# A change to a kernel

A Trainium2 kernel in raw Bass. Each change is traced through the code before it is run; then its result is given, and at the end why.

## The inputs

From the reference program:

~~~python
D_MODEL = 1024
BATCH = 1
SEQ = 256
DEPTH = 2
A_HEAD_DIM = 64
A_HEADS = D_MODEL // A_HEAD_DIM
DILATED_PAIRS = ((128, 1), (512, 4), (2048, 16))
DBLK = 128
MLA_HEADS = D_MODEL // 64
Q_RANK = 3 * D_MODEL // 8
KV_RANK = D_MODEL // 4
NOPE_DIM = 64
ROPE_DIM = 32
QK_DIM = NOPE_DIM + ROPE_DIM
V_DIM = 64
QBLK = 128
ROPE_THETA = 10000.0
N_EXPERTS = 64
N_GROUPS = 8
TOPK_GROUPS = 4
TOP_K = 6
EXPERT_DIM = D_MODEL // 4
SHARED_DIM = D_MODEL // 4
ROUTED_SCALE = 2.5
EXPERT_BLOCK = 256
NORM_EPS = 1e-6
kernel_name = 'yoco_dilated_mla_moe_adaln_block'
_drawn_inputs = setup_inputs
def setup_inputs(seed: int = 0) -> dict:
    key = jax.random.key(seed)
    ks = jax.random.split(key, 40)
    ctr = [0]
    def nxt():
        ctr[0] += 1
        return ks[ctr[0] - 1]
    f32 = jnp.float32
    D = D_MODEL
    n_a, n_b = _layer_split()
    def w(shape, fan_in, scale=1.0):
        return jax.random.normal(nxt(), shape, f32) * (scale * fan_in ** -0.5)
    def gain(shape):
        return 1.0 + 0.05 * jax.random.normal(nxt(), shape, f32)
    def small(shape, s):
        return s * jax.random.normal(nxt(), shape, f32)
    x = jax.random.normal(nxt(), (BATCH, SEQ, D), f32)
    c = jax.random.normal(nxt(), (BATCH, D), f32)
    pos = (jnp.arange(SEQ, dtype=jnp.int32)[None, :]
           + jax.random.randint(nxt(), (BATCH, 1), 0, 64, dtype=jnp.int32))
    return {
        'x': x, 'c': c, 'pos': pos,
        'ada_w': w((DEPTH, D, 6 * D), D, 0.5),
        'ada_b': small((DEPTH, 6 * D), 0.05),
        'norm1_g': gain((DEPTH, D)),
        'norm2_g': gain((DEPTH, D)),
        'a_w_qkv': w((n_a, D, 3 * A_HEADS * A_HEAD_DIM), D),
        'a_q_norm': gain((n_a, A_HEAD_DIM)),
        'a_k_norm': gain((n_a, A_HEAD_DIM)),
        'a_w_o': w((n_a, A_HEADS * A_HEAD_DIM, D), A_HEADS * A_HEAD_DIM),
        'kv_ada_w': w((D, 2 * D), D, 0.5),
        'kv_ada_b': small((2 * D,), 0.05),
        'kv_norm_g': gain((D,)),
        'kv_w_down': w((D, KV_RANK + ROPE_DIM), D),
        'kv_latent_norm': gain((KV_RANK,)),
        'kv_w_uk': w((KV_RANK, MLA_HEADS * NOPE_DIM), KV_RANK),
        'kv_w_uv': w((KV_RANK, MLA_HEADS * V_DIM), KV_RANK),
        'kv_k_norm': gain((QK_DIM,)),
        'b_w_dq': w((n_b, D, Q_RANK), D),
        'b_q_latent_norm': gain((n_b, Q_RANK)),
        'b_w_uq': w((n_b, Q_RANK, MLA_HEADS * QK_DIM), Q_RANK),
        'b_q_norm': gain((n_b, QK_DIM)),
        'b_w_o': w((n_b, MLA_HEADS * V_DIM, D), MLA_HEADS * V_DIM),
        'moe_w_router': w((DEPTH, D, N_EXPERTS), D),
        'moe_router_bias': small((DEPTH, N_EXPERTS), 0.01),
        'moe_w_gate_up': w((DEPTH, N_EXPERTS, D, 2 * EXPERT_DIM), D),
        'moe_w_down': w((DEPTH, N_EXPERTS, EXPERT_DIM, D), EXPERT_DIM),
        'moe_shared_gate_up': w((DEPTH, D, 2 * SHARED_DIM), D),
        'moe_shared_down': w((DEPTH, SHARED_DIM, D), SHARED_DIM),
    }
def setup_inputs(seed=0):
    import zlib
    import numpy as np
    out = dict(_drawn_inputs(seed))
    spreads = {}
    factors = {'kv_norm_g': 4.284,
     'kv_latent_norm': 3.358,
     'kv_k_norm': 5.584,
     'b_q_latent_norm': 4.97,
     'b_q_norm': 7.57}
    for name, (base, spread) in spreads.items():
        noise = np.random.default_rng([zlib.crc32(name.encode()), seed]).standard_normal(out[name].shape)
        drawn = base * np.exp(spread * noise) if base else spread * noise
        out[name] = __import__('jax').numpy.asarray(drawn.astype(out[name].dtype))
    for name, factor in factors.items():
        out[name] = (out[name] * factor).astype(out[name].dtype)
    return out
~~~

## The kernel

This version passes the check below. Parts that the changes do not touch are left out, as marked.

~~~python
from contextlib import ExitStack
import numpy as np
import concourse.bass as bass
from concourse import mybir
P = 128
F32 = mybir.dt.float32
F32R = mybir.dt.float32r
I32 = mybir.dt.int32
ALU = mybir.AluOpType
ACT = mybir.ActivationFunctionType
AX_X = mybir.AxisListType.X
N = 256
NT = N // P
D = 1024
KT = D // P
H = 16
HD = 64
QR = 384
KVR = 256
ROPE = 32
QK = HD + ROPE
QW = 4 * QK
E = 64
G = 8
TOPG = 4
TOPK = 6
FE = 256
ROUTED_SCALE = 2.5
THETA = 10000.0
EPS = 1e-6
C = 64
FIRST_ADA = 8
OVER = 24
ITEMS = E + OVER
ADA_COL = 256
MASKED = -1e30
PI = float(np.float32(3.1415925))
RING = 5
CH = 2048
SC = 3 * P
# ... lines 41 to 45 left out
NCONST = _at
# ... lines 47 to 52 left out
NROWS = _at
NROWS_B = NROWS - P
def constants():
    c = np.zeros((P, NCONST), np.float32)
    q = np.arange(P)[:, None]
    k = np.arange(P)[None, :]
    def put(name, value):
        c[:, CO[name][0]:CO[name][1]] = value
# ... lines 61 to 65 left out
    put("logcount", np.where((dist >= 0) & (seen > 0), np.log(np.maximum(seen, 1)), MASKED))
    put("causal", np.where(dist >= 0, 0.0, MASKED))
    put("slot1", np.arange(1, C + 1)[None, :])
    put("iota", np.arange(OVER)[None, :])
    put("inv", np.power(np.float32(THETA), -np.arange(ROPE // 2, dtype=np.float32) / (ROPE // 2))[None, :])
    put("row", q)
    put("eps", EPS)
    put("halfpi", np.pi / 2)
    return c
def build(nc: bass.Bass, t: dict, out: bass.AP):
    with ExitStack() as ctx:
        sems = {}
        def sem(name):
            if name not in sems:
                sems[name] = ctx.enter_context(nc.semaphore(name))
            return sems[name]
        def sb(name, shape, dt=F32, scope=ctx):
            return scope.enter_context(nc.sbuf_tensor(name, shape, dt))
        bank = [ctx.enter_context(nc.psum_tensor(f"bank{i}", [P, 512], F32)) for i in range(8)]
        x = sb("x", [P, NT, D])
        xn = sb("xn", [P, NT, D])
        hT = sb("hT", [P, KT, N])
        gate = sb("gate", [P, 2, D])
        ring = sb("ring", [P, RING, CH])
        w_gu = [sb(f"w_gu{u}", [P, KT, 2 * FE]) for u in range(2)]
        w_dn = [sb(f"w_dn{u}", [P, FE // P, D]) for u in range(2)]
        w_router = sb("w_router", [P, 2, KT, E])
        cst = sb("cst", [P, NCONST])
        vcol = sb("vcol", [P, NROWS])
        bias_row = sb("bias_row", [P, 2, E])
        ropeg = sb("ropeg", [P, 2, ROPE])
        pos_q = sb("pos_q", [P, NT], I32)
        pos_qf = sb("pos_qf", [P, NT])
        csilu = sb("csilu", [P, KT])
        ada_row = sb("ada_row", [P, 256])
        mod = sb("mod", [P, 2 * 48 + 16])
        amp = sb("amp", [P, 5, KT])
        qk_gain = sb("qk_gain", [P, 2])
        small = sb("small", [P, 64])
        eps_c = cst[:, CO["eps"][0]:CO["eps"][1]]
        def const(name, rows=P):
            return cst[0:rows, CO[name][0]:CO[name][1]]
        def col(name, i=0, n=1, rows=P):
            return vcol[0:rows, VR[name][0] + i:VR[name][0] + i + n]
        with ExitStack() as early:
            rows_a = sb("rows_a", [P, P], scope=early)
            rows_b = sb("rows_b", [P, P], scope=early)
            diag = sb("diag", [P, KT, P], scope=early)
            pos_k = sb("pos_k", [P, N], I32, scope=early)
            pos_kf = sb("pos_kf", [P, N], scope=early)
        with ExitStack() as att:
            qT = sb("qT", [P, H, N], scope=att)
            kT = sb("kT", [P, H, N], scope=att)
# ... lines 119 to 123 left out
            rsum = sb("rsum", [P, H, NT], scope=att)
            with ExitStack() as first:
                qkn = sb("qkn", [P, 3, NT * N], scope=first)
                sq = sb("sq", [P, 2, NT * N], scope=first)
                ssq = sb("ssq", [P, 8, 8], scope=first)
                srt = sb("srt", [P, 8, 8], scope=first)
                srs = sb("srs", [P, 8, 8], scope=first)
            with ExitStack() as heads:
                s_sb = sb("s_sb", [P, 4, SC], scope=heads)
                p_sb = sb("p_sb", [P, 4, SC], scope=heads)
                pT_sb = sb("pT_sb", [P, 4, SC], scope=heads)
            with ExitStack() as second:
                q_sb = sb("q_sb", [P, NT, H, QK], scope=second)
                k_sb = sb("k_sb", [P, NT, H, QK], scope=second)
                kpe = sb("kpe", [P, NT, ROPE], scope=second)
                flat_kT = kT[:, :, :].rearrange("p h n -> p (h n)")
                at = [0]
                def in_kT(*shape):
                    n = int(np.prod(shape))
                    v = flat_kT[:, at[0]:at[0] + n]
                    at[0] += n
                    names = "abcd"[:len(shape)]
                    return v.rearrange(f"p ({' '.join(names)}) -> p {' '.join(names)}", **dict(zip(names, shape)))
                lat_kv = in_kT(NT, KVR)
                lat_q = in_kT(NT, QR)
# ... lines 149 to 153 left out
            def hs_row(r):
                return hs_rs[:, r, :, :].rearrange("p t h -> p (t h)")
            hkvT = qT[:, 0:8, :]
        with ExitStack() as moe:
            h_tok = sb("h_tok", [P, NT, D], scope=moe)
            y_hi = sb("y_hi", [P, D], F32R, scope=moe)
# ... lines 160 to 163 left out
            selw = sb("selw", [P, NT, 2, C], scope=moe)
            xg = sb("xg", [P, KT, 2 * C], scope=moe)
            sg = sb("sg", [P, FE], scope=moe)
            hh = sb("hh", [P, FE], scope=moe)
            hhT = sb("hhT", [P, FE // P, 2 * C], scope=moe)
            sh_g = sb("sh_g", [P, FE // P, N], scope=moe)
            sh_h = sb("sh_h", [P, FE // P, N], scope=moe)
            slot_of = sb("slot_of", [P, NT, ITEMS + 2], scope=moe)
            w_of = sb("w_of", [P, NT, ITEMS + 2], scope=moe)
            score = sb("score", [P, NT, E], scope=moe)
            choice = sb("choice", [P, NT, E + 2], scope=moe)
            left = sb("left", [P, NT, E + 2], scope=moe)
            chosen = sb("chosen", [P, NT, E], scope=moe)
            gsort = sb("gsort", [P, NT, G, 8], scope=moe)
            gsc = sb("gsc", [P, NT, G + TOPG], scope=moe)
            gleft = sb("gleft", [P, NT, G + TOPG], scope=moe)
            gtop = sb("gtop", [P, NT, 8], scope=moe)
            gmask = sb("gmask", [P, NT, G], scope=moe)
            etop = sb("etop", [P, NT, 8], scope=moe)
            rden = sb("rden", [P, NT], scope=moe)
            rtT = sb("rtT", [E, 2, N], scope=moe)
            count = sb("count", [E, 4], scope=moe)
            flag = sb("flag", [E, 4], scope=moe)
            place = sb("place", [E, 4], scope=moe)
            onehot = sb("onehot", [E, 5, OVER], scope=moe)
            tab_f = sb("tab_f", [1, OVER + 1], scope=moe)
            tab_i = sb("tab_i", [1, OVER + 2], I32, scope=moe)
        junk = sb("junk", [P, D])
        def q_flat(ti):
            return q_sb[:, ti, :, :].rearrange("p h d -> p (h d)")
        def rows_loads():
            loads = []
            for name in ("ada_b", "norm1_g", "norm2_g", "kv_ada_b", "kv_norm_g", "c", "b_q_latent_norm", "kv_latent_norm"):
                r0, r1 = VR[name]
                src = t[name]
                if len(src.shape) == 2:
                    src = src.rearrange("l (k p) -> (l k) p", p=P)
                else:
                    src = src.rearrange("(k p) -> k p", p=P)
                tile, off = (rows_a, 0) if r0 < P else (rows_b, P)
                loads.append((tile[r0 - off:r1 - off, :], src))
            for name, n, reps in (("a_q_norm", HD, 2), ("a_k_norm", HD, 2), ("b_q_norm", QK, 1), ("kv_k_norm", QK, 1)):
                src = t[name] if len(t[name].shape) == 2 else t[name].rearrange("(a n) -> a n", a=1)
                r = VR[name][0] - P
                for rep in range(reps):
                    loads.append((rows_b[r:r + 1, rep * n:rep * n + n], src))
            return loads
        ROWS_IN = 16 * len(rows_loads())
        chunks = []
        def chunk(name, src, k, n):
            chunks.append((name, src, k, n))
        def by_rows(w):
            return w.rearrange("(k p) n -> p k n", p=P)
        def ada_chunk(n):
            src, j = (t["ada_w"][n // 24], n % 24) if n < 48 else (t["kv_ada_w"], n - 48)
            chunk(("ada", n), by_rows(src)[:, :, j * 256:(j + 1) * 256], KT, 256)
# ... lines 220 to 231 left out
        for l in range(2):
# ... lines 233 to 244 left out
            for j in range(4):
                chunk(("wo", l, j), wo[:, :, j * 256:(j + 1) * 256], KT, 256)
            sgu = by_rows(t["moe_shared_gate_up"][l])
            for j in range(2):
                chunk(("sgu", l, j), sgu[:, :, j * 256:(j + 1) * 256], KT, 256)
            chunk(("sdn", l, 0), by_rows(t["moe_shared_down"][l]), 2, D)
        number = {c[0]: i for i, c in enumerate(chunks)}
        def slot(name):
            i = number[name]
            _, _, k, n = chunks[i]
            return ring[:, i % RING, 0:k * n].rearrange("p (k n) -> p k n", k=k)
        def link(eng, ins):
            s = sem("chain_" + eng[0])
            eng[1] += 1
            ins.then_inc(s, 1)
            eng[2].wait_ge(s, eng[1])
        block = ctx.enter_context(nc.Block())
        @block.sync
        def _(sp):
            def load_chunks(names):
                for name in names:
                    i = number[name]
                    _, src, k, n = chunks[i]
                    if i >= RING:
                        sp.wait_ge(sem("chunk_used"), i - RING + 1)
                    sp.dma_start(slot(name), src).then_inc(sem(f"chunk_in{i % RING}"), 16)
            def expert_pair(l, i, e0, e1, first):
                for half in range(2):
                    if not first:
                        sp.wait_ge(sem(f"gu_done{l}"), 2 * i + half - 1)
                    for u, e in ((0, e0), (1, e1)):
                        ks = slice(half * KT // 2, (half + 1) * KT // 2)
                        sp.dma_start(w_gu[u][:, ks, :], gu_src[l](e)[:, ks, :]).then_inc(sem(f"gu_in{l}{half}"), 16)
                for u, e in ((0, e0), (1, e1)):
                    if not first:
                        sp.wait_ge(sem(f"down_done{l}"), 2 * i + u - 1)
                    sp.dma_start(w_dn[u][:, :, :], dn_src[l](e)).then_inc(sem(f"dn_in{l}{u}"), 16)
            gu_all = t["moe_w_gate_up"].rearrange("l e (k p) n -> l p e k n", p=P)
            dn_all = t["moe_w_down"].rearrange("l e (k p) n -> l p e k n", p=P)
            gu_src = [lambda e, l=l: gu_all[l][:, bass.ds(e, 1), :, :].rearrange("p e k n -> p (e k) n") for l in range(2)]
            dn_src = [lambda e, l=l: dn_all[l][:, bass.ds(e, 1), :, :].rearrange("p e k n -> p (e k) n") for l in range(2)]
            order = [c[0] for c in chunks]
            cut = [number[("sdn", 0, 0)] + 1, len(order)]
            done = 0
            for l in range(2):
                before_wo = number[("wo", l, 0)]
                if l == 0:
                    load_chunks(order[0:before_wo])
                    done = before_wo
                else:
                    sp.wait_ge(sem("x_new"), 2)
                expert_pair(l, 0, 0, 1, True)
                load_chunks(order[done:cut[l]])
                done = cut[l]
                if l == 0:
                    ahead = order[done:done + RING]
                with sp.Fori(1, E // 2) as i:
                    expert_pair(l, i, 2 * i, 2 * i + 1, False)
                sp.wait_ge(sem("table"), l + 1)
                trips = sp.value_load(tab_i[0:1, OVER:OVER + 1], min_val=E // 2, max_val=ITEMS // 2)
                with sp.If(trips > E // 2):
                    with sp.Fori(E // 2, trips) as i:
                        e0 = sp.value_load(tab_i[0:1, bass.ds(2 * i - E, 1)], min_val=0, max_val=E - 1)
                        e1 = sp.value_load(tab_i[0:1, bass.ds(2 * i - E + 1, 1)], min_val=0, max_val=E - 1)
                        expert_pair(l, i, e0, e1, False)
                if l == 0:
                    load_chunks(ahead)
                    done += RING
            sp.wait_ge(sem("x_new"), 4)
            sp.dma_start(out.rearrange("b (t p) d -> p (b t) d", p=P), x[:, :, :]).then_inc(sem("stored"), 16)
            sp.wait_ge(sem("stored"), 16)
        @block.tensor
        def _(pe):
            def use(name):
                i = number[name]
                pe.wait_ge(sem(f"chunk_in{i % RING}"), 16 * (i // RING + 1))
                return slot(name)
            def used(ins):
                ins.then_inc(sem("chunk_used"), 1)
            def mm(o, a, b, first, last):
                return nc.tensor.matmul(o, a, b, start=first, stop=last)
            def tr(o, a, rows=P):
                return nc.tensor.transpose(o, a, const("ident")[0:rows, 0:rows])
            def norm_transposes(n):
                pe.wait_ge(sem("xn_ready"), 2 * n + 2)
                for j in range(4):
                    for kk in range(2):
                        for ti in range(NT):
                            k = 2 * j + kk
                            last = tr(bank[j][:, kk * N + ti * P:kk * N + (ti + 1) * P], xn[:, ti, k * P:(k + 1) * P])
                    last.then_inc(sem("xT_ps"), 1)
                pe.wait_ge(sem("hT_dve"), 2 * (n + 1))
                pe.wait_ge(sem("hT_act"), 2 * (n + 1))
            ada_next = [0]
            def ada_columns():
                n = ada_next[0]
                pe.wait_ge(sem("row_sb"), n)
                for m in range(2):
                    c = ADA_COL + 2 * (n - 1) + m
                    last = mm(bank[7][:, c:c + 1], ada_row[:, m * P:(m + 1) * P], const("ones")[:, 0:1], True, True)
                return last
            def ada_step():
                if ada_next[0]:
                    ada_columns()
                w = use(("ada", ada_next[0]))
                for k in range(KT):
                    r = 32 * (k % 4)
                    last = mm(bank[7][r:r + 1, 0:256], csilu[:, k:k + 1], w[:, k, :], k < 4, k >= 4)
                used(last)
                ada_next[0] += 1
            def gates(l):
                for g in range(2):
                    pe.wait_ge(sem("diag"), 2 * l + g + 1)
                    for half in range(2):
                        b = bank[half]
                        mm(b[:, :], const("ones"), diag[:, 4 * half:4 * half + 4, :].rearrange("p k n -> p (k n)"), True, True)\
                            .then_inc(sem("gate_ps"), 1)
                    pe.wait_ge(sem("gate_sb"), 2 * (2 * l + g) + 2)
            def attention(l, q_of, k_of):
                heads, pairs = H * l, H // 2 * l
                def scores(g):
                    if g >= 2:
                        pe.wait_ge(sem("s_ready"), heads + 2 * g - 2)
                    for c0, c1, kn in ((0, P, P), (P, SC, N)):
                        for h in (2 * g, 2 * g + 1):
                            last = mm(bank[h % 4][:, c0:c1], q_of(h)[:, c0:c0 + P], k_of(h)[:, 0:kn], True, True)
                    last.then_inc(sem("s_ps"), 1)
                def p_transposes(h):
                    pe.wait_ge(sem("p_norm"), heads + h + 1)
                    if h >= 2:
                        pe.wait_ge(sem("pT_sb"), heads + h - 1)
                    for c in range(3):
                        last = tr(bank[4 + h % 2][:, c * P:(c + 1) * P], p_sb[:, h % 4, c * P:(c + 1) * P])
                    last.then_inc(sem("pT_ps"), 1)
                def values(g):
                    pe.wait_ge(sem("pT_sb"), heads + 2 * g + 2)
                    if g >= 1:
                        pe.wait_ge(sem("o_sb"), pairs + g)
                    for q, c, ti in ((0, 0, 0), (1, 1, 0), (1, 2, 1)):
                        for u, h in enumerate((2 * g, 2 * g + 1)):
                            last = mm(bank[6][u * HD:(u + 1) * HD, q * P:(q + 1) * P], v_sb[:, ti, h * HD:(h + 1) * HD],
                                      pT_sb[:, h % 4, c * P:(c + 1) * P], c < 2, c != 1)
                    last.then_inc(sem("o_ps"), 1)
# ... lines 388 to 402 left out
                for c in range(4):
                    w = use(("wo", l, c))
                    for ti in range(NT):
                        for k in range(KT):
                            last = mm(bank[4 + c][:, ti * N:(ti + 1) * N], hT[:, k, ti * P:(ti + 1) * P], w[:, k, :],
                                      k == 0, k == KT - 1)
                    used(last)
            def experts(l):
                for ti in range(NT):
                    for k in range(KT):
                        last = mm(bank[4][:, ti * E:(ti + 1) * E], hT[:, k, ti * P:(ti + 1) * P], w_router[:, l, k, :],
                                  k == 0, k == KT - 1)
                last.then_inc(sem("logits"), 1)
                for j in range(4):
                    ti, half = j // 2, j % 2
                    for k in range(4):
                        last = tr(bank[j][:, k * P:(k + 1) * P], hT[:, 4 * half + k, ti * P:(ti + 1) * P])
                    last.then_inc(sem("h_ps"), 1)
                def shared_gate_up(j):
                    w = use(("sgu", l, j))
                    for f in range(2):
                        for k in range(KT):
                            last = mm(bank[6 + j][:, f * N:(f + 1) * N], w[:, k, f * P:(f + 1) * P], hT[:, k, :],
                                      k == 0, k == KT - 1)
                    used(last)
                shared_gate_up(0)
                pe.wait_ge(sem("chosen"), l + 1)
                pe.wait_ge(sem("score"), l + 1)
                mm(bank[4][:, 0:E], const("tri"), chosen[:, 0, :], True, True)
                mm(bank[4][:, E:2 * E], const("ones"), chosen[:, 0, :], True, False)
                mm(bank[4][:, E:2 * E], const("tri"), chosen[:, 1, :], False, True).then_inc(sem("ranks"), 1)
                for ti in range(NT):
                    last = mm(bank[5][0:E, 0:1], chosen[:, ti, :], const("ones")[:, 0:1], ti == 0, ti == NT - 1)
                last.then_inc(sem("counts"), 1)
                shared_gate_up(1)
                pe.wait_ge(sem("flags"), l + 1)
                mm(bank[5][0:E, 4:7], const("tri")[0:E, 0:E], flag[:, 0:3], True, False)
                mm(bank[5][0:E, 5:7], const("ones")[0:E, 0:E], flag[:, 0:2], False, False)
                mm(bank[5][0:E, 6:7], const("ones")[0:E, 0:E], flag[:, 0:1], False, True)
                mm(bank[5][0:1, 8:9], flag[:, 3:4], const("ones")[0:E, 0:1], True, True).then_inc(sem("places"), 1)
                pe.wait_ge(sem("slots"), l + 1)
                pe.wait_ge(sem("sh_g"), l + 1)
# ... lines 445 to 449 left out
                pe.wait_ge(sem("sh_h"), l + 1)
                pe.wait_ge(sem("tabT"), l + 1)
                pe.wait_ge(sem("onehot"), l + 1)
                for ti in range(NT):
                    o = bank[7][:, ti * OVER:(ti + 1) * OVER]
                    for c in range(3):
                        mm(o, rtT[:, 0, ti * P:(ti + 1) * P], onehot[:, c, :], c == 0, False)
                    mm(o, const("ones")[0:E, :], onehot[:, 3, :], False, True)
                for ti in range(NT):
                    mm(bank[7][:, 64 + ti * OVER:64 + (ti + 1) * OVER], rtT[:, 1, ti * P:(ti + 1) * P], onehot[:, 4, :],
                       True, True)
                mm(bank[7][0:1, 128:128 + OVER], const("row")[0:E, :], onehot[:, 4, :], True, True)\
                    .then_inc(sem("over_ps"), 1)
                w = use(("sdn", l, 0))
                pe.wait_ge(sem("h_act"), 2 * l + 2)
                pe.wait_ge(sem("h_dve"), 2 * l + 2)
                for ti in range(NT):
                    for half in range(2):
                        for f in range(2):
                            last = nc.tensor.matmul(bank[2 * ti + half][:, :], sh_h[:, f, ti * P:(ti + 1) * P],
                                                    w[:, f, half * 512:(half + 1) * 512], start=f == 0, stop=False,
                                                    skip_group_check=True)
                used(last)
                pe.wait_ge(sem("table"), l + 1)
                def gate_up(p):
                    pe.wait_ge(sem(f"xg_ready{l}"), p + 1)
                    pe.wait_ge(sem(f"st_ready{l}"), p + 1)
                    for half in range(2):
                        pe.wait_ge(sem(f"gu_in{l}{half}"), 32 * p + 32)
                        for k in range(half * KT // 2, (half + 1) * KT // 2):
                            for u in range(2):
                                last = mm(bank[5][u * C:(u + 1) * C, :], xg[:, k, u * C:(u + 1) * C], w_gu[u][:, k, :],
                                          k == 0, k == KT - 1)
                        last.then_inc(sem(f"gu_done{l}"), 1)
                def scatter(count, stop):
                    pe.wait_ge(sem(f"y_act{l}"), 2 * count)
                    pe.wait_ge(sem(f"y_dve{l}"), count)
                    for ti in range(NT):
                        for half in range(2):
                            for y in (y_hi, y_lo):
                                last = nc.tensor.matmul(bank[2 * ti + half][:, :], st[:, ti * P:(ti + 1) * P],
                                                        y[:, half * 512:(half + 1) * 512], start=False,
                                                        stop=stop and y is y_lo, skip_group_check=True)
                    return last
                def gather(count):
                    pe.wait_ge(sem(f"sel_ready{l}"), count)
                    for k in range(KT):
                        b = bank[4 if k < 4 else 7]
                        for ti in range(NT):
                            last = mm(b[:, (k % 4) * P:(k % 4 + 1) * P], h_tok[:, ti, k * P:(k + 1) * P],
                                      sel[:, ti, :, :].rearrange("p u c -> p (u c)"), ti == 0, ti == NT - 1)
                    last.then_inc(sem(f"gath_done{l}"), 1)
                def middle(p):
                    pe.wait_ge(sem(f"hh_ready{l}"), p + 1)
                    for f in range(2):
                        last = tr(bank[6][:, f * P:(f + 1) * P], hh[:, f * P:(f + 1) * P])
                    last.then_inc(sem(f"hhT_done{l}"), 1)
                def weights_transposed(p):
                    pe.wait_ge(sem(f"selw_ready{l}"), p + 1)
                    for ti in range(NT):
                        last = tr(bank[5][:, ti * P:(ti + 1) * P], selw[:, ti, :, :].rearrange("p u c -> p (u c)"))
                    last.then_inc(sem(f"stT_done{l}"), 1)
                def down(p):
                    pe.wait_ge(sem(f"hhT_sb{l}"), p + 1)
                    for u in range(2):
                        pe.wait_ge(sem(f"dn_in{l}{u}"), 16 * p + 16)
                    for half in range(2):
                        if half == 1:
                            pe.wait_ge(sem(f"xg_ready{l}"), p + 2)
                        for f in range(2):
                            for u in range(2):
                                ins = mm(bank[6 + half][u * C:(u + 1) * C, :], hhT[:, f, u * C:(u + 1) * C],
                                         w_dn[u][:, f, half * 512:(half + 1) * 512], f == 0, f == 1)
                                if half == 1 and f == 1:
                                    ins.then_inc(sem(f"down_done{l}"), 1)
                gather(1)
                trips = pe.value_load(tab_i[0:1, OVER:OVER + 1], min_val=E // 2, max_val=ITEMS // 2)
                with pe.Fori(0, trips) as p:
                    gate_up(p)
                    scatter(p + 1, False)
                    middle(p)
                    gather(p + 2)
                    weights_transposed(p)
                    down(p)
                scatter(trips + 1, True).then_inc(sem("routed"), 1)
            pe.wait_ge(sem("rows_in"), ROWS_IN)
            pe.wait_ge(sem("const_in"), 16)
            tr(bank[7][:, 0:P], rows_a[:, :])
            nc.tensor.transpose(bank[7][:, P:NROWS], rows_b[0:NROWS_B, :], const("ident")[0:NROWS_B, 0:NROWS_B])\
                .then_inc(sem("vcol_ps"), 1)
            pe.wait_ge(sem("csilu"), 1)
            for n in range(FIRST_ADA):
                ada_step()
            ada_columns().then_inc(sem("ada_ps"), 1)
            norm_transposes(0)
            def qk_transposes(c):
                pe.wait_ge(sem("qkv_sb"), c + 1)
                if c >= 2:
                    pe.wait_ge(sem("qkT_sb"), c - 1)
                for b2 in range(2):
                    for ti in range(NT):
                        last = tr(bank[4 + c % 2][:, b2 * N + ti * P:b2 * N + (ti + 1) * P],
                                  qkn[:, c % 3, ti * N + b2 * P:ti * N + (b2 + 1) * P])
                last.then_inc(sem("qkT_ps"), 1)
            for c in range(12):
                w = use(("qkv", 0, c))
                if c >= 4:
                    pe.wait_ge(sem("qkv_sb"), c - 3)
                for ti in range(NT):
                    for k in range(KT):
                        last = mm(bank[c % 4][:, ti * N:(ti + 1) * N], hT[:, k, ti * P:(ti + 1) * P], w[:, k, :],
                                  k == 0, k == KT - 1)
                used(last)
# ... lines 563 to 567 left out
            pe.wait_ge(sem("qkT_sb"), 8)
            pair = lambda tt: (lambda h: tt[HD * (h % 2):HD * (h % 2) + HD, h // 2, :])
            attention(0, pair(qT), pair(kT))
            norm_transposes(1)
            experts(0)
            norm_transposes(2)
            for i, (name, b, n) in enumerate(((("kvd", 1, 0), 4, KVR), (("kvd", 1, 1), 5, ROPE), (("dq", 1, 0), 6, 256),
                                              (("dq", 1, 1), 7, QR - 256))):
                w = use(name)
                src = hkvT if name[0] == "kvd" else hT
                for ti in range(NT):
                    for k in range(KT):
                        last = mm(bank[b][:, ti * n:(ti + 1) * n], src[:, k, ti * P:(ti + 1) * P], w[:, k, :],
                                  k == 0, k == KT - 1)
                used(last)
# ... lines 583 to 587 left out
            def up(name, src, kn, n, banks):
                w = use(name)
                for ti in range(NT):
                    for half, b in enumerate(banks[ti]):
                        for k in range(kn):
                            last = mm(bank[b][:, 0:n], src[:, k, ti * P:(ti + 1) * P], w[:, k, half * n:(half + 1) * n],
                                      k == 0, k == kn - 1)
                used(last)
# ... lines 596 to 616 left out
            for g in range(8):
                pe.wait_ge(sem("qk_norm"), g // 2 + 2)
                for side, (src, b) in enumerate(((q_sb, 0), (k_sb, 2))):
                    if g >= 2:
                        pe.wait_ge(sem("mT_act" if side == 0 else "mT_dve"), g - 1)
# ... lines 622 to 634 left out
        def _(act):
            A = ["act", 0, act]
            def after(name):
                act.wait_ge(sem("chunk_used"), number[name] + 1)
            def copy(o, i, **kw):
                return nc.scalar.activation(o, i, ACT.Copy, **kw)
            act.dma_start(x[:, :, :], t["x"].rearrange("b (t p) d -> p (b t) d", p=P)).then_inc(sem("x_in"), 16)
            act.dma_start(cst[:, :], t["consts"]).then_inc(sem("const_in"), 16)
# ... lines 643 to 652 left out
            act.dma_start(pos_k[:, :], t["pos"].broadcast_to([P, N])).then_inc(sem("small_in"), 16)
            act.dma_start(pos_q[:, :], t["pos"].rearrange("b (t p) -> p (b t)", p=P), allow_slow_non_contiguous=True).then_inc(sem("small_in"), 16)
            act.wait_ge(sem("vcol"), 1)
            nc.scalar.activation(csilu[:, :], col("c", 0, 8), ACT.Silu).then_inc(sem("csilu"), 1)
            def ada_rows(n):
                after(("ada", n))
                copy(ada_row[:, :], bank[7][:, 0:256]).then_inc(sem("row_sb"), 1)
            def gates(l):
                for g in range(2):
                    if l == 1 and g == 0:
                        act.wait_ge(sem("x_new"), 2)
                    for half in range(2):
                        act.wait_ge(sem("gate_ps"), 2 * (2 * l + g) + half + 1)
                        copy(gate[:, g, half * 512:(half + 1) * 512], bank[half][:, :]).then_inc(sem("gate_sb"), 1)
            def norm(n, outs):
                if n == 0:
                    act.wait_ge(sem("x_in"), 16)
                else:
                    act.wait_ge(sem("x_new"), n)
                for ti in range(NT):
                    link(A, nc.scalar.activation(junk[:, :], x[:, ti, :], ACT.Square, accum_out=small[:, ti:ti + 1]))
# ... lines 674 to 684 left out
            def attention(l):
                heads, pairs = H * l, H // 2 * l
                for g in range(H // 2 + 3):
# ... lines 688 to 705 left out
                    if g >= 3:
                        act.wait_ge(sem("o_ps"), pairs + g - 2)
                        copy(hT[:, g - 3, :], bank[6][:, 0:N]).then_inc(sem("o_sb"), 1)
                gates(l)
            def experts(l):
# ... lines 711 to 719 left out
                def gathered(count):
                    act.wait_ge(sem(f"gath_done{l}"), count)
                    for b, k in ((7, 4), (4, 0)):
                        last = copy(xg[:, k:k + 4, :].rearrange("p k c -> p (k c)"), bank[b][:, :])
                    last.then_inc(sem(f"xg_ready{l}"), 1)
# ... lines 725 to 727 left out
                with act.Fori(0, trips) as p:
                    act.wait_ge(sem(f"gu_done{l}"), 2 * p + 2)
                    nc.scalar.activation(sg[:, :], bank[5][:, 0:FE], ACT.Silu).then_inc(sem(f"silu_done{l}"), 1)
                    gathered(p + 2)
                    act.wait_ge(sem(f"st_ready{l}"), p + 2)
                    act.wait_ge(sem(f"down_done{l}"), 2 * p + 2)
                    for half in range(2):
                        copy(y_hi[:, half * 512:(half + 1) * 512], bank[6 + half][:, :], scale=w_slot[:, :])\
# ... lines 736 to 797 left out
            def qk_root(n):
                act.wait_ge(sem("qk_ss"), n + 1)
                r = slice(0, 32) if n == 0 else slice(8 * n - 8, 8 * n)
                nc.scalar.activation(hs_row(3 if n == 0 else 2)[:, r], hs_row(1 if n == 0 else 0)[:, r], ACT.Sqrt, bias=eps_c,
                                     scale=1.0 / QK).then_inc(sem("qk_rt"), 1)
# ... lines 803 to 824 left out
        def _(dve):
            V = ["dve", 0, dve]
            v = nc.vector
            def after(name):
                dve.wait_ge(sem("chunk_used"), number[name] + 1)
            def flat(a):
                return a.rearrange("p a b -> p (a b)")
# ... lines 832 to 842 left out
            def modulation(biases, amps):
                for (b0, bn, bias) in biases:
                    last = v.tensor_tensor(mod[:, b0:b0 + bn], bank[7][:, ADA_COL + b0:ADA_COL + b0 + bn], bias, ALU.add)
                link(V, last)
                for a, s0, g in amps:
                    last = v.scalar_tensor_tensor(out=amp[:, a, :], in0=mod[:, s0:s0 + 8], scalar=1.0, in1=g, op0=ALU.add,
                                                  op1=ALU.mult)
                last.then_inc(sem("amp"), 1)
# ... lines 851 to 853 left out
            def gate_diagonal(l, g):
                s0 = 48 * l + (16 if g == 0 else 40)
                if 2 * l + g:
                    dve.wait_ge(sem("gate_ps"), 2 * (2 * l + g))
                v.tensor_tensor(diag[:, :, :], const("ident").unsqueeze(1).broadcast_to([P, KT, P]),
                                mod[:, s0:s0 + 8].unsqueeze(2).broadcast_to([P, KT, P]), ALU.mult)\
                    .then_inc(sem("diag"), 1)
# ... lines 861 to 874 left out
            def attention(l):
# ... lines 876 to 915 left out
                for c in range(4):
# ... lines 917 to 921 left out
                    ins = v.tensor_tensor(xs, xs, gj, ALU.add)
                ins.then_inc(sem("x_new"), 1)
                dve.wait_ge(sem("x_new"), 2 * l + 1)
            def experts(l):
                big = 1e30
# ... lines 927 to 978 left out
                def of_pair(table, p):
                    return table[:, :, bass.ds(2 * p, 2)].unsqueeze(3).broadcast_to([P, NT, 2, C])
                def select(p):
                    v.tensor_tensor(sel[:, :, :, :], slot1, of_pair(slot_of, p), ALU.is_equal)\
                        .then_inc(sem(f"sel_ready{l}"), 1)
# ... lines 984 to 1012 left out
                with dve.Fori(0, trips) as p:
# ... lines 1014 to 1019 left out
                    dve.wait_ge(sem(f"silu_done{l}"), p + 1)
                    v.tensor_tensor(hh[:, :], sg[:, :], bank[5][:, FE:2 * FE], ALU.mult).then_inc(sem(f"hh_ready{l}"), 1)
                    dve.wait_ge(sem(f"hhT_done{l}"), p + 1)
                    v.tensor_copy(flat(hhT[:, :, :]), bank[6][:, 0:FE]).then_inc(sem(f"hhT_sb{l}"), 1)
                    dve.wait_ge(sem(f"stT_done{l}"), p + 1)
                    v.tensor_reduce(w_slot[:, :], bank[5][:, 0:N], AX_X, ALU.add)
                    v.tensor_scalar(st[:, :], bank[5][:, 0:N], 0.0, None, ALU.is_gt).then_inc(sem(f"st_ready{l}"), 1)
                    dve.wait_ge(sem(f"st_ready{l}"), p + 2)
                    for half in range(2):
# ... lines 1029 to 1034 left out
                for ti in range(NT):
                    for half in range(2):
                        c = slice(half * 512, (half + 1) * 512)
                        link(V, v.tensor_tensor(junk[:, c], bank[2 * ti + half][:, :], gate[:, 1, c], ALU.mult))
                        ins = v.tensor_tensor(x[:, ti, c], x[:, ti, c], junk[:, c], ALU.add)
                ins.then_inc(sem("x_new"), 1)
                dve.wait_ge(sem("x_new"), 2 * l + 2)
            norm(0, ((0, 0, hT),))
            v.tensor_scalar(negrel[:, 0:P], pos_kf[:, 0:P], pos_qf[:, 0:1], None, ALU.subtract)
# ... lines 1044 to 1092 left out
            def rotate(a, b, s, c, shape):
                names = "abc"[:len(shape) - 1]
                sizes = dict(zip(names, shape[1:]))
                r = [rt[:, n, 0:int(np.prod(shape[1:]))].rearrange(f"p ({' '.join(names)}) -> p {' '.join(names)}", **sizes)
                     for n in range(4)]
                for n, (m, f) in enumerate(((a, c), (b, s), (a, s), (b, c))):
                    last = v.tensor_tensor(r[n], m, f, ALU.mult)
                link(V, last)
                v.tensor_tensor(a, r[0], r[1], ALU.subtract)
                link(V, v.tensor_tensor(b, r[2], r[3], ALU.add))
# ... lines 1103 to 1113 left out
            def q_norm(j):
                dve.wait_ge(sem("qk_rt"), j + 2)
                r = slice(8 * j, 8 * j + 8)
                link(V, v.reciprocal(hs_row(4)[:, r], hs_row(2)[:, r]))
                qj = q_sb[:, :, 4 * j:4 * j + 4, :]
                v.tensor_tensor(qj, qj, hs_row(4)[:, r].rearrange("p (t h) -> p t h", t=NT).unsqueeze(3)
                                .broadcast_to([P, NT, 4, QK]), ALU.mult).then_inc(sem("qk_norm"), 1)
            def k_norm():
                dve.wait_ge(sem("qk_rt"), 1)
                link(V, v.reciprocal(hs_row(5), hs_row(3)))
                for ti in range(NT):
                    kn = k_sb[:, ti, :, 0:HD]
                    v.tensor_tensor(kn, kn, hs_rs[:, 5, ti, :].unsqueeze(2).broadcast_to([P, H, HD]), ALU.mult)
                    last = v.tensor_tensor(k_sb[:, ti, :, HD:QK], kpe[:, ti:ti + 1, :].broadcast_to([P, H, ROPE]),
                                           hs_rs[:, 5, ti, :].unsqueeze(2).broadcast_to([P, H, ROPE]), ALU.mult)
                last.then_inc(sem("qk_norm"), 1)
# ... lines 1130 to 1156 left out
        def _(pool):
            nc.gpsimd.memset(rows_b[:, :], 0.0).then_inc(sem("rows_zero"), 1)
_INS = ["x", "c", "pos", "ada_w", "ada_b", "norm1_g", "norm2_g", "a_w_qkv", "a_q_norm", "a_k_norm", "a_w_o", "kv_ada_w",
# ... lines 1160 to 1162 left out
def kernel(**inputs):
# ... lines 1164 to 1167 left out
    for name in _INS + ["consts"]:
        a = np.ascontiguousarray(constants() if name == "consts" else inputs[name])
        arrays[f"in_{name}"] = a
        tensors[name] = nc.dram_tensor(f"in_{name}", a.shape, mybir.dt.from_np(a.dtype), kind="ExternalInput").ap()
    out = nc.dram_tensor("out", (1, N, D), F32, kind="ExternalOutput").ap()
# ... lines 1173 to 1176 left out
~~~

## The check

Each version is built for the chip and then run in the instruction-level simulator with its race detector on. The run must end, and the outputs must be finite and agree with the reference within bounds. A version can fail by a data race, a semaphore race, a deadlock, NaN or inf, wrong values, a read of memory that it has not written, or a refusal by the build. The simulator fills memory that was never written with NaN and refuses most reads of bytes that still belong to an earlier tile.

## Change 1, to the kernel above

~~~diff
--- before.py
+++ after.py
@@ -87,8 +87,9 @@
         hT = sb("hT", [P, KT, N])
         gate = sb("gate", [P, 2, D])
         ring = sb("ring", [P, RING, CH])
-        w_gu = [sb(f"w_gu{u}", [P, KT, 2 * FE]) for u in range(2)]
-        w_dn = [sb(f"w_dn{u}", [P, FE // P, D]) for u in range(2)]
+        w_gu_0 = [sb(f"w_gu_0{u}", [P, KT, 2 * FE]) for u in range(2)]
+        w_dn_0 = [sb(f"w_dn_0{u}", [P, FE // P, D]) for u in range(2)]
+        w_dn_1 = [xn, hT[:, :, :].rearrange("p (f a) n -> p f (a n)", f=FE // P)]
         w_router = sb("w_router", [P, 2, KT, E])
         cst = sb("cst", [P, NCONST])
         vcol = sb("vcol", [P, NROWS])
@@ -188,9 +189,9 @@
             onehot = sb("onehot", [E, 5, OVER], scope=moe)
             tab_f = sb("tab_f", [1, OVER + 1], scope=moe)
             tab_i = sb("tab_i", [1, OVER + 2], I32, scope=moe)
+            w_gu_1 = [sb(f"w_gu_1{u}", [P, KT, 2 * FE], scope=moe) for u in range(2)]
+        w_gu, w_dn = [w_gu_0, w_gu_1], [w_dn_0, w_dn_1]
         junk = sb("junk", [P, D])
-        def q_flat(ti):
-            return q_sb[:, ti, :, :].rearrange("p h d -> p (h d)")
         def rows_loads():
             loads = []
             for name in ("ada_b", "norm1_g", "norm2_g", "kv_ada_b", "kv_norm_g", "c", "b_q_latent_norm", "kv_latent_norm"):
@@ -268,17 +269,19 @@
                     if i >= RING:
                         sp.wait_ge(sem("chunk_used"), i - RING + 1)
                     sp.dma_start(slot(name), src).then_inc(sem(f"chunk_in{i % RING}"), 16)
-            def expert_pair(l, i, e0, e1, first):
+            def pair_loads(l, i, which, e0, e1, last_user):
                 for half in range(2):
-                    if not first:
-                        sp.wait_ge(sem(f"gu_done{l}"), 2 * i + half - 1)
+                    if last_user is not None:
+                        sp.wait_ge(sem(f"gu_done{l}"), 2 * last_user + 1 + half)
                     for u, e in ((0, e0), (1, e1)):
                         ks = slice(half * KT // 2, (half + 1) * KT // 2)
-                        sp.dma_start(w_gu[u][:, ks, :], gu_src[l](e)[:, ks, :]).then_inc(sem(f"gu_in{l}{half}"), 16)
+                        sp.dma_start(w_gu[which][u][:, ks, :], gu_src[l](e)[:, ks, :]).then_inc(sem(f"gu_in{l}{which}{half}"), 16)
+                if which == 1 and last_user is None:
+                    sp.wait_ge(sem("chunk_used"), number[("sgu", l, 1)] + 1)
                 for u, e in ((0, e0), (1, e1)):
-                    if not first:
-                        sp.wait_ge(sem(f"down_done{l}"), 2 * i + u - 1)
-                    sp.dma_start(w_dn[u][:, :, :], dn_src[l](e)).then_inc(sem(f"dn_in{l}{u}"), 16)
+                    if last_user is not None:
+                        sp.wait_ge(sem(f"down_done{l}"), 2 * last_user + 1 + u)
+                    sp.dma_start(w_dn[which][u][:, :, :], dn_src[l](e)).then_inc(sem(f"dn_in{l}{which}{u}"), 16)
             gu_all = t["moe_w_gate_up"].rearrange("l e (k p) n -> l p e k n", p=P)
             dn_all = t["moe_w_down"].rearrange("l e (k p) n -> l p e k n", p=P)
             gu_src = [lambda e, l=l: gu_all[l][:, bass.ds(e, 1), :, :].rearrange("p e k n -> p (e k) n") for l in range(2)]
@@ -293,20 +296,27 @@
                     done = before_wo
                 else:
                     sp.wait_ge(sem("x_new"), 2)
-                expert_pair(l, 0, 0, 1, True)
+                pair_loads(l, 0, 0, 0, 1, None)
                 load_chunks(order[done:cut[l]])
                 done = cut[l]
                 if l == 0:
                     ahead = order[done:done + RING]
-                with sp.Fori(1, E // 2) as i:
-                    expert_pair(l, i, 2 * i, 2 * i + 1, False)
+                sp.wait_ge(sem("x_new"), 2 * l + 1)
+                pair_loads(l, 1, 1, 2, 3, None)
+                with sp.Fori(1, E // 4) as d:
+                    pair_loads(l, 2 * d, 0, 4 * d, 4 * d + 1, 2 * d - 2)
+                    pair_loads(l, 2 * d + 1, 1, 4 * d + 2, 4 * d + 3, 2 * d - 1)
                 sp.wait_ge(sem("table"), l + 1)
                 trips = sp.value_load(tab_i[0:1, OVER:OVER + 1], min_val=E // 2, max_val=ITEMS // 2)
+                def overflow(i, n, last_user):
+                    e0 = sp.value_load(tab_i[0:1, bass.ds(n, 1)], min_val=0, max_val=E - 1)
+                    e1 = sp.value_load(tab_i[0:1, bass.ds(n + 1, 1)], min_val=0, max_val=E - 1)
+                    pair_loads(l, i, 0, e0, e1, last_user)
                 with sp.If(trips > E // 2):
-                    with sp.Fori(E // 2, trips) as i:
-                        e0 = sp.value_load(tab_i[0:1, bass.ds(2 * i - E, 1)], min_val=0, max_val=E - 1)
-                        e1 = sp.value_load(tab_i[0:1, bass.ds(2 * i - E + 1, 1)], min_val=0, max_val=E - 1)
-                        expert_pair(l, i, e0, e1, False)
+                    overflow(E // 2, 0, E // 2 - 2)
+                with sp.If(trips > E // 2 + 1):
+                    with sp.Fori(E // 2 + 1, trips) as i:
+                        overflow(i, 2 * i - E, i - 1)
                 if l == 0:
                     load_chunks(ahead)
                     done += RING
@@ -471,14 +481,14 @@
                                                     skip_group_check=True)
                 used(last)
                 pe.wait_ge(sem("table"), l + 1)
-                def gate_up(p):
+                def gate_up(p, which, turn):
                     pe.wait_ge(sem(f"xg_ready{l}"), p + 1)
                     pe.wait_ge(sem(f"st_ready{l}"), p + 1)
                     for half in range(2):
-                        pe.wait_ge(sem(f"gu_in{l}{half}"), 32 * p + 32)
+                        pe.wait_ge(sem(f"gu_in{l}{which}{half}"), 32 * turn)
                         for k in range(half * KT // 2, (half + 1) * KT // 2):
                             for u in range(2):
-                                last = mm(bank[5][u * C:(u + 1) * C, :], xg[:, k, u * C:(u + 1) * C], w_gu[u][:, k, :],
+                                last = mm(bank[5][u * C:(u + 1) * C, :], xg[:, k, u * C:(u + 1) * C], w_gu[which][u][:, k, :],
                                           k == 0, k == KT - 1)
                         last.then_inc(sem(f"gu_done{l}"), 1)
                 def scatter(count, stop):
@@ -509,28 +519,34 @@
                     for ti in range(NT):
                         last = tr(bank[5][:, ti * P:(ti + 1) * P], selw[:, ti, :, :].rearrange("p u c -> p (u c)"))
                     last.then_inc(sem(f"stT_done{l}"), 1)
-                def down(p):
+                def down(p, which, turn):
                     pe.wait_ge(sem(f"hhT_sb{l}"), p + 1)
                     for u in range(2):
-                        pe.wait_ge(sem(f"dn_in{l}{u}"), 16 * p + 16)
+                        pe.wait_ge(sem(f"dn_in{l}{which}{u}"), 16 * turn)
                     for half in range(2):
                         if half == 1:
                             pe.wait_ge(sem(f"xg_ready{l}"), p + 2)
                         for f in range(2):
                             for u in range(2):
                                 ins = mm(bank[6 + half][u * C:(u + 1) * C, :], hhT[:, f, u * C:(u + 1) * C],
-                                         w_dn[u][:, f, half * 512:(half + 1) * 512], f == 0, f == 1)
+                                         w_dn[which][u][:, f, half * 512:(half + 1) * 512], f == 0, f == 1)
                                 if half == 1 and f == 1:
                                     ins.then_inc(sem(f"down_done{l}"), 1)
                 gather(1)
                 trips = pe.value_load(tab_i[0:1, OVER:OVER + 1], min_val=E // 2, max_val=ITEMS // 2)
-                with pe.Fori(0, trips) as p:
-                    gate_up(p)
+                def pair(p, which, turn):
+                    gate_up(p, which, turn)
                     scatter(p + 1, False)
                     middle(p)
                     gather(p + 2)
                     weights_transposed(p)
-                    down(p)
+                    down(p, which, turn)
+                with pe.Fori(0, E // 4) as d:
+                    pair(2 * d, 0, d + 1)
+                    pair(2 * d + 1, 1, d + 1)
+                with pe.If(trips > E // 2):
+                    with pe.Fori(E // 2, trips) as p:
+                        pair(p, 0, p - E // 2 + E // 4 + 1)
                 scatter(trips + 1, True).then_inc(sem("routed"), 1)
             pe.wait_ge(sem("rows_in"), ROWS_IN)
             pe.wait_ge(sem("const_in"), 16)
~~~

### Trace

1. Hunks in order.
- Buffers: `w_gu`/`w_dn` become `w_gu_0`/`w_dn_0`, same shapes. `w_dn_1` aliases `xn` and a view of `hT`.
- Moe scope: `w_gu_1` is added, two tiles of [P, 8, 512] F32. `q_flat` is removed.
- SP helper: `pair_loads` gains `which` and `last_user`. Semaphores become `gu_in{l}{which}{half}` and `dn_in{l}{which}{u}`, and there is a new wait on `chunk_used`.
- SP loop: pairs 0 and 1 are loaded up front, then 15 double trips, then overflow pairs into set 0 under two Ifs.
- PE: `gate_up` and `down` take `which, turn`. The loop is 16 double trips, then an If with a Fori.

2. Shapes of the aliases. `xn` is [P, 2, 1024], the shape of `w_dn_0[u]`. `hT` is [P, 8, 256]; `"p (f a) n -> p f (a n)"` with f=2 gives a=4 and [P, 2, 1024], with steps 1024 and 1, dense. `w_dn[which][u][:, f, half * 512:(half + 1) * 512]` slices 512 columns of F32 in SBUF, legal as a moving operand. Partitions come from dim 0 only. The DMA destination has the same form.

3. Space, which grows by 32 KiB inside moe.
- Persistent large tiles: x, xn, hT and gate at 8 each, ring 40, `w_gu_0` 32, `w_dn_0` 16, router 4, or 124 KiB.
- `cst` is about 5 KiB if both masks are 384 wide. The other small persistent tiles are about 3.3 KiB. The base is near 132.3 KiB.
- Moe: about 30 KiB from `h_tok` through `sh_h`, taking the hidden tiles as `y_lo`, `st`, `sel` and `w_slot`. The tables add about 7.2 KiB, and `w_gu_1` adds 32 KiB, giving 69.2 KiB.
- The sum is about 201.5 KiB. The Trainium skill, page SBUF, gives about 208 KiB usable, so roughly 6.5 KiB remain. Some sizes are hidden, but none suggests another large tile.

4. What else occupies the bytes of `w_gu_1`? It starts near base + 37 KiB and ends near base + 69 KiB. The att scope puts `qT` and `kT` at base + 0..32 KiB, then hidden tiles, then `first`/`heads`/`second`. So `w_gu_1` overlies attention scratch.
- The load follows `sp.wait_ge(sem("x_new"), 2 * l + 1)`. That value is posted by DVE at the end of `attention(l)`, after the output projection. The projection consumed `o_sb` copies, which consumed `pT_sb`, `p_norm` and the scores, so the printed consumers are behind it.
- For l=1, `w_gu_1` is not touched until x_new reaches 3. Pair 31 of layer 0 was its last user, and layer 1 attention starts after x_new 2, which follows `routed`.

5. Could a layer 1 value be written into the att region before layer 0's experts, above the old moe end, and now be destroyed? `negrel` is written before attention(0). Layer 1 has a separate `causal` constant. `pos_qf` and `ropeg`, from which rotary values come, are persistent, while `pos_kf` is only `early`. `lat_kv` and its companions lie in `kT`, which moe already overlaid. The lines of attention that would settle this fully are left out; nothing printed shows such a survivor.

6. When is `hT` free for `w_dn_1[1]`? Its printed readers in PE `experts` are the logits, the `h_ps` transposes, `shared_gate_up(0)` and `shared_gate_up(1)`. The last ends in `used(last)`, and SP waits `sem("chunk_used"), number[("sgu", l, 1)] + 1` before the down loads. The TensorE page states that matmuls complete in program order, so the earlier readers are finished too. Both `xn` and `hT` writers are covered because PE waited on `xn_ready`, `hT_dve` and `hT_act` in `norm_transposes`. ACT and DVE lines in experts are partly left out; `h_tok` is built from the banks after `h_ps`, which gives them no visible need of `xn` or `hT`.

7. Are the aliases overwritten too early afterwards? norm(2) writes `xn` and `hT` after x_new 2. That follows `routed`, which comes after every `down` on PE, and PE had waited for each `dn_in`. So DMA writes, reads and the next writes are ordered. In layer 1 the output comes from `x`, not `xn`.

8. Can the new `chunk_used` wait deadlock? `load_chunks(order[done:cut[l]])` is issued before it, and `cut[l]` lies past `sgu`. Reaching `sgu 1` on PE needs `chosen` and `score`, not pair 1. The x_new wait likewise comes after the `wo` chunks are queued. Progress is possible.

9. SP counts. `gu_done` rises 2 per pair and `down_done` 2 per pair.
- d=1, i=2: last user 0, waits `gu_done` 1 then 2, and `down_done` 1 then 2. These are exactly pair 0's posts. Experts 4, 5.
- d=1, i=3: last user 1, waits 3, 4 and 3, 4. Experts 6, 7.
- d=8, i=16: last user 14, waits 29 and 30. Experts 32, 33.
- d=15, i=31: last user 29, waits 59 and 60. Experts 62, 63.

The `down_done` post for u=0 comes on its half=1, f=1 matmul, the last read of `w_dn[..][0]`; u=1 posts one later. Each wait covers the tile it frees.

10. PE counts. Each turn adds 32 to `gu_in{l}{which}{half}` and 16 to `dn_in{l}{which}{u}`. d=0 waits 32 and 16; d=7 waits 256 and 128; d=15 waits 512 and 256. Could a later load fill an earlier count? The DMA page warns of this for transfers in flight that share a semaphore. The two DMAs of one half are both needed for the full 32, and the next pair of that set is issued only after `gu_done` or `down_done` of its user, past the PE wait. No mixing occurs.

11. Overflow. With trips=32 neither SP If is taken and PE skips its If; 32 pairs have run. With trips=33, SP loads i=32 from entries 0 and 1 after last user 30: `gu_done` 61, 62. PE uses turn 32 - 32 + 16 + 1 = 17, matching the 17th load of set 0. With trips=34, i=33 reads entries 2 and 3, last user 32, waits 65 and 66, and PE turn is 18. At trips=44 the last i=43 reads entries 22 and 23, inside OVER=24, turn 28. `tab_i` reads stay behind `table`.

12. The other engines keep `Fori(0, trips)` and wait by p on `gu_done`, `down_done`, `stT_done` and `gath_done`. PE posts them in the same order with p = 2d and 2d+1: d=15 ends at gather(33), then p=32 starts at scatter(33). `scatter(trips + 1, True)` stays outside the If. Banks and start flags are unchanged, so no PSUM pairing is new.

13. Removed names. No printed line calls `q_flat`. The hidden lines may not be guessed at. `w_gu` and `w_dn` are rebound before `build` reaches the blocks. The new semaphores are 8 plus 8, replacing 4 plus 4. The printed families suggest a total well under 256.

14. Weighing. No fault follows from the printed lines. The riskiest new access is the DMA of odd pairs' down weights into `hT` while layer work still reads it. It is closed by `sp.wait_ge(sem("chunk_used"), number[("sgu", l, 1)] + 1)`. The overlay of `w_gu_1` on attention scratch is closed by the wait on `x_new` 2l+1. Remaining doubt lies in hidden attention and experts lines and in the space sum. The forecast is that the version will pass.

Verdict before the run: it passes the check (chance of passing: 84 in 100).

### Result

The version passed the check.

## Why change 1 passed

A near version failed with a semaphore race:

~~~text
SemaphoreRace: PE (I-2264) waits for semaphore $106 gu_in00 >= 64, which can be met by SP (I-204) (incremented it to 48), SP (I-205) (incremented it to 64) and also by SP (I-231) (incremented it to 80), SP (I-238) (incremented it to 96): on hardware the wait may pass after either.
~~~

From that version to this one (the hunks that bear on the fault; one other is left out):

~~~diff
--- before.py
+++ after.py
@@ -276,5 +276,5 @@
                     for u, e in ((0, e0), (1, e1)):
                         ks = slice(half * KT // 2, (half + 1) * KT // 2)
-                        sp.dma_start(w_gu[which][u][:, ks, :], gu_src[l](e)[:, ks, :]).then_inc(sem(f"gu_in{l}{half}"), 16)
+                        sp.dma_start(w_gu[which][u][:, ks, :], gu_src[l](e)[:, ks, :]).then_inc(sem(f"gu_in{l}{which}{half}"), 16)
                 if which == 1 and last_user is None:
                     sp.wait_ge(sem("chunk_used"), number[("sgu", l, 1)] + 1)
@@ -282,5 +282,5 @@
                     if last_user is not None:
                         sp.wait_ge(sem(f"down_done{l}"), 2 * last_user + 1 + u)
-                    sp.dma_start(w_dn[which][u][:, :, :], dn_src[l](e)).then_inc(sem(f"dn_in{l}{u}"), 16)
+                    sp.dma_start(w_dn[which][u][:, :, :], dn_src[l](e)).then_inc(sem(f"dn_in{l}{which}{u}"), 16)
             gu_all = t["moe_w_gate_up"].rearrange("l e (k p) n -> l p e k n", p=P)
             dn_all = t["moe_w_down"].rearrange("l e (k p) n -> l p e k n", p=P)
@@ -482,12 +482,12 @@
                 used(last)
                 pe.wait_ge(sem("table"), l + 1)
-                def gate_up(p, w_gu):
+                def gate_up(p, which, turn):
                     pe.wait_ge(sem(f"xg_ready{l}"), p + 1)
                     pe.wait_ge(sem(f"st_ready{l}"), p + 1)
                     for half in range(2):
-                        pe.wait_ge(sem(f"gu_in{l}{half}"), 32 * p + 32)
+                        pe.wait_ge(sem(f"gu_in{l}{which}{half}"), 32 * turn)
                         for k in range(half * KT // 2, (half + 1) * KT // 2):
                             for u in range(2):
-                                last = mm(bank[5][u * C:(u + 1) * C, :], xg[:, k, u * C:(u + 1) * C], w_gu[u][:, k, :],
+                                last = mm(bank[5][u * C:(u + 1) * C, :], xg[:, k, u * C:(u + 1) * C], w_gu[which][u][:, k, :],
                                           k == 0, k == KT - 1)
                         last.then_inc(sem(f"gu_done{l}"), 1)
@@ -520,8 +520,8 @@
                         last = tr(bank[5][:, ti * P:(ti + 1) * P], selw[:, ti, :, :].rearrange("p u c -> p (u c)"))
                     last.then_inc(sem(f"stT_done{l}"), 1)
-                def down(p, w_dn):
+                def down(p, which, turn):
                     pe.wait_ge(sem(f"hhT_sb{l}"), p + 1)
                     for u in range(2):
-                        pe.wait_ge(sem(f"dn_in{l}{u}"), 16 * p + 16)
+                        pe.wait_ge(sem(f"dn_in{l}{which}{u}"), 16 * turn)
                     for half in range(2):
                         if half == 1:
~~~

The easiest thing to break was the count PE uses to recognise a loaded set. The new loader keeps two pairs in flight. SP starts pair 2's half 0 once `gu_done{l}` reaches 1, which is pair 0's post, so PE need not yet have passed its wait for pair 1.

In the near version both sets incremented `gu_in{l}{half}`, and PE waited for `32 * p + 32`. For p=1 that is 64. The message names exactly this: I-204 and I-205 raise `gu_in00` to 48 and 64, while I-231 and I-238, likely pair 2's two loads, raise it to 80 and 96. Increments from pair 2 could stand in for missing ones from pair 1.

Here `sem(f"gu_in{l}{which}{half}")` and `32 * turn` give each set its own count. Pair 2 adds to set 0's semaphore, and it is issued only after a `gu_done` post that follows PE's wait for 32 on that semaphore. At most one turn per semaphore is therefore open. `dn_in{l}{which}{u}` with `16 * turn` works the same way through `down_done`; a run with only that pair left shared was not run.

The message reports the ambiguous wait, and the Trainium skill's DMA page gives the advice that cures it here: one semaphore per in-flight slot.

On a chip. No chip run of this version is shown, and a pass in the simulator leaves that open.

The trace in hindsight. The forecast was right. Step 10 decided it: it asked whether a later load could fill an earlier count and closed that with the `gu_done` and `down_done` waits, helped by step 9's counts. Step 12 is false in "p=32 starts at scatter(33)": `pair` calls `gate_up(32)` first and `scatter(33)` second. Its "d=15 ends at gather(33)" is also false, since `weights_transposed(31)` and `down(31, 1, 16)` follow. The verdict is unaffected. Steps 3 to 6 and 13 rested partly on left-out lines. The result settles for this build and simulator that the space fits, that no hidden line needs `q_flat`, and that the aliases of `xn`, `hT` and attention scratch raise no race on the simulated input.

To carry over. When single buffering of DMA loads becomes double buffering, check for each completion semaphore that the next load adding to it which the consumer's wait does not count is issued only after the consumer has passed that wait, or only after the increments which that wait counts have arrived. A semaphore shared by both buffers fails this when neither order holds, even when the buffers themselves are guarded.
